# A change to a kernel

A Trainium2 kernel in raw Bass. Each change is traced through the code before it is run; then its result is given, and at the end why.

## The inputs

From the reference program:

~~~python
D_MODEL = 1024
BATCH = 1
SEQ = 512
DEPTH = 1
DEC_BATCH = 8
DEC_SEQ = 1
PAST_LEN = 4096
PAGE_SIZE = 128
D_MIX = D_MODEL
D_SSM = D_MIX // 2
D_GMLP = D_MIX - D_SSM
SSM_GROUP = 16
N_SSM_GROUPS = D_SSM // SSM_GROUP
SSM_STATE = 64
CHUNK = 128
N_GMLP_HEADS = 4
GMLP_HEAD = D_GMLP // N_GMLP_HEADS
N_EXPERT_GROUPS = 4
EXPERTS_PER_GROUP = 8
N_EXPERTS = N_EXPERT_GROUPS * EXPERTS_PER_GROUP
TOP_K_INNER = 2
D_EXPERT = D_MODEL // 2
D_IN = 2 * D_SSM + 2 * D_GMLP
EPS = 1e-6
DT_MIN = 1e-3
DT_MAX = 1e-1
kernel_name = 'hymba_s5_gmlp_hmoe_step'
~~~

The reference program's inputs, by name, type and shape:

~~~text
x_prompt: float32 [1, 512, 1024]
x_sample: float32 [8, 1, 1024]
state_ssm_re: float32 [1, 8, 32, 64]
state_ssm_im: float32 [1, 8, 32, 64]
norm1_g: float32 [1, 1024]
w_in: float32 [1, 1024, 2048]
lam_re: float32 [1, 32, 64]
lam_im: float32 [1, 32, 64]
log_dt: float32 [1, 32]
ssm_b_re: float32 [1, 32, 64, 16]
ssm_b_im: float32 [1, 32, 64, 16]
ssm_c_re: float32 [1, 32, 16, 64]
ssm_c_im: float32 [1, 32, 16, 64]
ssm_d: float32 [1, 32, 16]
gmlp_norm_g: float32 [1, 4, 128]
gmlp_w_s: float32 [1, 4, 128, 128]
gmlp_b_s: float32 [1, 4, 128]
out_norm_ssm_g: float32 [1, 512]
out_norm_gmlp_g: float32 [1, 512]
w_out: float32 [1, 1024, 1024]
norm2_g: float32 [1, 1024]
w_router_group: float32 [1, 1024, 4]
b_router_group: float32 [1, 4]
w_router_expert: float32 [1, 1024, 32]
b_router_expert: float32 [1, 32]
w_gate: float32 [1, 32, 1024, 512]
w_up: float32 [1, 32, 1024, 512]
w_down: float32 [1, 32, 512, 1024]
final_norm_g: float32 [1024]
~~~

## The kernel

This version passes the check below. Parts that the changes do not touch are left out, as marked.

~~~python
import itertools
import math
from contextlib import ExitStack
import concourse.bass as bass
from concourse import mybir
D = 1024
DS = 512
NP_, NS = 512, 8
NTOK = NP_ + NS
NT = 5
ROWS = [128, 128, 128, 128, NS]
KD = D // 128
NQ, NST = 16, 128
T = 4
NB = NP_ // T
# ... lines 16 to 20 left out
NG, EPG, NE = 4, 8, 32
DE = 512
# ... lines 23 to 36 left out
def build(nc, a, o):
    f32, i32, bf16 = mybir.dt.float32, mybir.dt.int32, mybir.dt.bfloat16
    ALU, ACT, AX = mybir.AluOpType, mybir.ActivationFunctionType, mybir.AxisListType
    ctx = ExitStack()
    with ctx:
        def sb(name, shape, dt=f32):
            return ctx.enter_context(nc.sbuf_tensor(name, shape, dt))
# ... lines 44 to 46 left out
        x2_d = nc.dram_tensor("x2_d", (NTOK, D), f32, kind="Internal").ap()
        y2_d = nc.dram_tensor("y2_d", (2 * NTOK, D), f32, kind="Internal").ap()
        mem = sb("mem", [128, ARENA + 24928])
# ... lines 50 to 64 left out
        def view(at, *shape):
            return at_word(ARENA + at, *shape)
        QT = at_word(0, NQ, 2, 160)
        MT = at_word(5120, NQ, 128)
        U = at_word(7168, NQ, UC)
# ... lines 70 to 105 left out
        sigT = cut(0, 4, NTOK)
# ... lines 107 to 120 left out
        hn2 = [cut(0, D), cut(2048, D)]
        x2 = view(12288, NT, D)
        gfb = view(18432, D)
        xg = view(19456, 2, DE)
        xgT = view(21504, 2, KD, C)
        hT = view(22528, 2, 4, C)
        yst = cut(0, 2, DE)
        y_kept = cut(1024, D)
        gated = cut(2048, 2, DE)
        sg, hh = gated, gated
        yin = ring[:, 6:9, :].rearrange("p s (c n) -> p (s c) n", n=D)
        ident = sb("ident", [128, 128])
        tiny = sb("tiny", [128, 96])
        ss = tiny[:, 34:66].rearrange("p (a n) -> p a n", a=4)
        fx = tiny[:, 66:71]
        epsc = tiny[:, 71:72]
        halfpi = tiny[:, 72:73]
        half_ss, half_mean, second = (tiny[:, 74 + k:75 + k] for k in range(3))
        row_base = tiny[:, 77:78]
        g2 = tiny[:, 84:92]
        st = sb("st", [128, 64])
        def early(at, *shape):
            return view(22368 + at, *shape)
        def small(at, *shape):
            return view(23808 + at, *shape)
# ... lines 146 to 154 left out
        tbl = small(0, NE, 2).bitcast(i32)
        tblx = small(64, NX + 1, 2).bitcast(i32)
        ig = small(100, 2).bitcast(i32)
        isc = small(102, 2).bitcast(i32)
        igx = small(104, 2).bitcast(i32)
        cw = small(106, 2, NT)
# ... lines 161 to 171 left out
        xxg = view(17408, DE)
        xyst = xxg
        xhT = view(23040, 4, C)
        xxgT = view(23296, KD, C)
        xsg = view(23296, DE)
        xhh = xsg
        xprod = view(17408, 2 * NT, NE)
        xtile = view(17728, 3, 2 * NT)
        xoh = as_bf16(view(17760, NT * (NX + 1))).rearrange("p (k x) -> p k x", k=2 * NT)
        xentry = as_bf16(view(17856, 2 * NT * (NX + 1))).rearrange("p (k x w) -> p k x w", k=2 * NT, w=2)
        xrow = view(18048, 4, NE)
        vi = sb("vi", [128, C])
        iot = vi[:, :]
        rank_at = early(1160, C)
        ids = view(18176, 4, 2 * NE)
        ohb = sb("ohb", [128, NT, 32], bf16)
        trib = sb("trib", [128, 128], bf16)
        oneb = sb("oneb", [128, 128], bf16)
        iof = iot[:, 0:NE]
# ... lines 191 to 201 stand in the diff
        x_in = [sem(f"x_in{u}") for u in range(2)]
        w_full = [sem(f"w_full{s}") for s in range(NSLOT)]
        pk_in, b_in, mid_in = map(sem, "pk_in b_in mid_in".split())
        st_out = sem("st_out")
        consts, ws_masked = sem("consts"), sem("ws_masked")
# ... lines 207 to 222 left out
        n2sq, n2rt, hn2_rdy, rest_in, x2T_ps, x2T_ev, lg_ps, lg_ev, wr_rdy, rt_rdy = map(
            sem, "n2sq n2rt hn2_rdy rest_in x2T_ps x2T_ev lg_ps lg_ev wr_rdy rt_rdy".split())
# ... lines 225 to 232 left out
        xg_in = [sem(f"xg_in{u}") for u in range(2)]
        y_out = [sem(f"y_out{u}") for u in range(2)]
        xgT_ps, xgT_ev, gu_ps, sg_rdy, h_done, hT_ps, hT_ev, dn_ps, y_cp = map(
            sem, "xgT_ps xgT_ev gu_ps sg_rdy h_done hT_ps hT_ev dn_ps y_cp".split())
        y_in = [sem(f"y_in{t}") for t in range(NT)]
        x2_out, zero_out, tokens_rdy, cw3_rdy, cw_ps, picks_rdy, rest_out, y_last = map(
            sem, "x2_out zero_out tokens_rdy cw3_rdy cw_ps picks_rdy rest_out y_last".split())
        f_acc, f_ps, f_sum, f_sq, f_rt, f_done, f_out = map(sem, "f_acc f_ps f_sum f_sq f_rt f_done f_out".split())
        block = ctx.enter_context(nc.Block())
# ... lines 242 to 250 stand in the diff
            UNITS += [(e, 0), (e, 1), (e - 1, 2)]
        UNITS += [(NE - 3, 2)] + [(e, j) for e in range(NE - 2, NE) for j in range(3)]
        def place_of(e, j):
            q = UNITS.index((e, j))
# ... lines 255 to 266 left out
        def u_copy(ql, e, half):
            ps = (psA, psB)[half]
            src = ps[32 * ql:32 * ql + 32, :, 0:256].rearrange("p (m h) (b j) -> p j m h b", h=2, j=T)[:, 3 - e]
            dst = U[32 * e:32 * e + 32, :, NS:NS + NB].rearrange("p (x l) (h b) -> p l x h b", l=4, h=2)[:, ql, 2 * half:2 * half + 2]
            return dst, src
        U_SAMPLE = {3: 0, 0: NS + NB}
        def u_sample(ql, e, half):
            at, ps = U_SAMPLE[e], (psA, psB)[half]
            src = ps[32 * ql:32 * ql + 32, :, 256:256 + NS].rearrange("p (m h) n -> p h m n", h=2)[:, 1]
            dst = U[32 * e:32 * e + 32, :, at:at + NS].rearrange("p (x l) n -> p l x n", l=4)[:, ql, 2 * half:2 * half + 2]
            return dst, src
        own = {0: psA[:, 2:4, :], 1: psB[:, 0:2, :], 2: psB[:, 2:4, :], 3: psA[:, 2:4, :], 4: psA[:, 0:2, :]}
        def stored(eng, n, u):
            if not isinstance(n, int) or n > 0:
                eng.wait_ge(y_out[u], n * 16)
        @block.sync
        def _(sp):
# ... lines 284 to 288 left out
            for t in range(NT):
                sp.dma_start(x2[0:ROWS[t], t, :], xsrc(t)).then_inc(x_in[t // 3], 16)
# ... lines 291 to 303 left out
            sp.wait_ge(consts, 5)
            sp.dma_start(y2_d[0:1024, :].rearrange("(a p) n -> p a n", p=128), zeros.unsqueeze(1).to_broadcast([128, 8, D])).then_inc(zero_out, 16)
            sp.dma_start(y2_d[1024:2 * NTOK, :], zeros[0:2 * NTOK - 1024]).then_inc(zero_out, 16)
# ... lines 307 to 312 left out
            def store_x2(n):
                t = ORDER[n]
                sp.wait_ge(o_ev, n + 1 if n < NT - 1 else NT + 1)
                sp.dma_start(x2_d[t * 128:t * 128 + ROWS[t], :], x2[0:ROWS[t], t, :]).then_inc(x2_out, 16)
            sp.wait_ge(s_ev, NH)
            sp.dma_start(g2, a["norm2_g"]).then_inc(rest_in, 16)
            sp.dma_start(brb[:, 0:NG], a["b_router_group"].to_broadcast([128, NG])).then_inc(rest_in, 16)
            sp.dma_start(brb[:, NG:], a["b_router_expert"].to_broadcast([128, NE])).then_inc(rest_in, 16)
            sp.wait_ge(mixb_rdy, 4)
            sp.dma_start(wr, a["w_router"]).then_inc(rest_in, 16)
# ... lines 323 to 337 left out
            sp.wait_ge(x2_out, 16 * NT)
            load(9)
            for q in range(NSLOT, 3 * NE):
# ... lines 341 to 343 left out
                elif j_old == 1:
                    sp.wait_ge(gu_ps, e_old + 1)
                else:
# ... lines 347 to 352 stand in the diff
                sp.dma_start(x2[0:ROWS[t], t, :], x2_d[t * 128:t * 128 + ROWS[t], :]).then_inc(y_in[t], 16)
            for t in LAST_ORDER[0:3]:
                residual(t)
            sp.wait_ge(rest_out, 1)
# ... lines 357 to 372 stand in the diff
            steps = [0]
            def link(ins):
                steps[0] += 1
                ins.then_inc(act_step, 1)
                act.wait_ge(act_step, steps[0])
# ... lines 378 to 383 left out
            def scale_x(k):
                act.wait_ge(in_k[IN_GROUP[k]], 32 * IN_GROUP.count(IN_GROUP[k]))
                A(xTg[:, k, :], xTg[:, k, :], ACT.Copy, scale=g1[:, k:k + 1]).then_inc(xg_rdy, 1)
# ... lines 387 to 393 left out
            A(sc[:, 3, :], sc[:, 0, :], ACT.Exp, scale=4.0)
            A(pw[:, 3], pw[:, 1], ACT.Sin, scale=TWO_PI_IN)
            A(pw[:, 4], pw[:, 1], ACT.Sin, scale=PI_IN).then_inc(trig_rdy, 1)
            for k in range(2, KD):
                scale_x(k)
            for t in range(NT):
                act.wait_ge(x_in[t // 3], X_ROWS[t // 3] * 16)
                ins = A(junk[t][0:ROWS[t]], x2[0:ROWS[t], t, :], ACT.Square, accum_out=st[0:ROWS[t], t:t + 1])
            link(ins)
            A(st[:, 8:13], st[:, 0:5], ACT.Sqrt, scale=1.0 / D, bias=epsc[:, :]).then_inc(rms_rdy, 1)
            act.wait_ge(diag_rdy, 1)
            for t in range(4):
                act.wait_ge(vb_ps, t + 1)
                A(vb[:, t, :], psA[:, t, :], ACT.Gelu, scale=st[:, 16 + t:17 + t]).then_inc(vb_ev, 1)
# ... lines 408 to 412 left out
            def squares(t):
                v = vb[:, t, :] if t < 4 else vbs[0:NS]
                for h in range(NH):
                    A(vsq[:, t, 128 * h:128 * h + 128] if t < 4 else vsq_s[h][0:NS], v[:, 128 * h:128 * h + 128], ACT.Square,
                      accum_out=st[0:ROWS[t], 24 + 4 * t + h:25 + 4 * t + h])
# ... lines 418 to 421 left out
            link(A(vbs[0:NS], vbs[0:NS], ACT.Gelu, scale=st[0:NS, 20:21]))
            squares(4)
            link(A(st[0:1, 63:64], st[0:1, 63:64], ACT.Copy))
            A(st[:, 24:44], st[:, 24:44], ACT.Sqrt, scale=1.0 / 128, bias=epsc[:, :]).then_inc(gr, 1)
            act.wait_ge(xa_ps, 2)
            act.wait_ge(consts, 3)
# ... lines 428 to 436 left out
            A(r0, r0, ACT.Sin, scale=TWO_PI_IN)
            A(r1, r1, ACT.Sin, scale=-TWO_PI_IN, bias=halfpi[:, :]).then_inc(rot_rdy, 1)
# ... lines 439 to 447 left out
            def decay(w):
                if w:
                    act.wait_ge(dec_used, w)
                A(dec[:, :, 1:NB], sc[:, 3, 4 * w:4 * w + 4].unsqueeze(2).to_broadcast([128, 4, NB - 1]), ACT.Copy).then_inc(dec_rdy, 1)
            act.wait_ge(consts, 2)
# ... lines 453 to 467 left out
            def square_b(m):
                act.wait_ge(yb_rdy, m + 1)
                A(sT[:, m, :], uT[:, m, :], ACT.Square).then_inc(sqb_rdy, 1)
# ... lines 471 to 482 left out
            def root_of_sums(ready):
                A(rrow.rearrange("p (a n) -> p a n", a=2), psA[:, 0:2, 0:HALF], ACT.Sqrt, scale=1.0 / DS, bias=epsc[:, :]).then_inc(ready, 1)
# ... lines 485 to 490 left out
            for m in range(4):
                act.wait_ge(ya_rdy, m + 1)
                A(sigT[:, m, :], mixA[:, m, :], ACT.Square).then_inc(sqa_rdy, 1)
# ... lines 494 to 496 left out
            def square(n, t):
# ... lines 498 to 501 left out
                A(hn2[n % 2][0:r], x2[0:r, t, :], ACT.Square, accum_out=ss[0:r, 0, t:t + 1]).then_inc(n2sq, 1)
                act.wait_ge(n2sq, n + 1)
                A(ss[0:r, 1, t:t + 1], ss[0:r, 0, t:t + 1], ACT.Sqrt, scale=1.0 / D, bias=epsc[0:r, :]).then_inc(n2rt, 1)
            def normed(n, t):
                r = ROWS[t]
                act.wait_ge(rt_rdy, n + 1 if n < NT - 1 else NT + 1)
                A(hn2[n % 2][0:r], x2[0:r, t, :], ACT.Copy, scale=ss[0:r, 3, t:t + 1]).then_inc(hn2_rdy, 1)
                act.wait_ge(hn2_rdy, n + 1)
                act.dma_start(hn2_d[t * 128:t * 128 + r, :], hn2[n % 2][0:r]).then_inc(hn2_out[n % 2], 16)
            def x2T_copy(n, t):
                act.wait_ge(x2T_ps, n + 1)
                r = ROWS[t]
# ... lines 514 to 531 left out
            A(hn2[0][:, 0:512], x2[:, 3, 0:512], ACT.Square, accum_out=half_ss).then_inc(n2sq, 1)
# ... lines 533 to 536 left out
            A(hn2[0][:, 512:1024], x2[:, 3, 512:1024], ACT.Square, accum_out=ss[:, 0, 3:4]).then_inc(n2sq, 1)
            act.wait_ge(n2sq, NT + 1)
            act.wait_ge(rt_rdy, NT)
            A(ss[:, 1, 3:4], ss[:, 0, 3:4], ACT.Sqrt, scale=1.0 / D, bias=half_mean).then_inc(n2rt, 1)
# ... lines 541 to 543 left out
            A(fx[:, 0:1], epsc[:, :], ACT.Silu)
# ... lines 545 to 553 left out
            def tile_step(s, i, u, before=True):
                ps, other = (psA, psB)[u], (psA, psB)[1 - u]
                x0 = act.value_load(xb[0:1, bass.ds(s, 1)], min_val=0, max_val=NX)
                x1 = act.value_load(xb[0:1, bass.ds(s + 1, 1)], min_val=0, max_val=NX)
# ... lines 558 to 586 left out
            A(fx[:, 0:1], epsc[:, :], ACT.Sqrt)
# ... lines 588 to 590 left out
            for h in range(2):
                A(y_kept[0:C, 512 * h:512 * h + 512], psA[64 * h:64 * h + 64, 3, :], ACT.Copy).then_inc(y_last, 1)
            act.wait_ge(dn_ps, NE)
            act.wait_ge(picks_rdy, 1)
# ... lines 595 to 610 stand in the diff
            steps = [0]
            def link(ins):
                steps[0] += 1
                ins.then_inc(dve_step, 1)
                dve.wait_ge(dve_step, steps[0])
            def tt(out, x, y, op):
                return V.tensor_tensor(out, x, y, op)
            def ts(out, x, s1, s2, op1, op2=None):
                return V.tensor_scalar(out, x, s1, s2, op1) if op2 is None else V.tensor_scalar(out, x, s1, s2, op1, op2)
            V.memset(epsc[:, :], EPS)
            V.memset(halfpi[:, :], math.pi / 2)
            link(V.memset(st[:, :], 1.0))
            V.memset(ss[:, :, :], 1.0).then_inc(ms_rdy, 1)
# ... lines 624 to 626 left out
            e5 = idx[:, 0:5].unsqueeze(1).to_broadcast([128, NQ, 5])
            by5 = lambda v: v.unsqueeze(2).to_broadcast([128, NQ, 5])
            dve.wait_ge(pk_in, 16)
            dve.wait_ge(dt_rdy, 1)
            dve.wait_ge(consts, 1)
# ... lines 632 to 647 left out
            link(V.reciprocal(c[12], c[8]))
# ... lines 649 to 671 left out
            k_r = c[14].unsqueeze(2).to_broadcast([128, NQ, 16])
            k_i = c[15].unsqueeze(2).to_broadcast([128, NQ, 16])
            cmul(Bc[:, 0], Bc[:, 1], k_r, k_i, Bb[:, 0], Bb[:, 1], prod1[:, :, 0, :], prod1[:, :, 1, :])
            Lb = lambda r: Lp[:, r, :, 0:T].unsqueeze(3).to_broadcast([128, NQ, T, 16])
            Bx = lambda r: Bc[:, r].unsqueeze(2).to_broadcast([128, NQ, T, 16])
            def input_map(r):
                link(tt(prod1, Lb(0), Bx(r), ALU.mult))
                link(tt(prod2, Lb(1), Bx(1 - r), ALU.mult))
                for g in range(2):
                    h = slice(64 * g, 64 * g + 64)
# ... lines 682 to 687 left out
            link(V.reciprocal(st[:, 16:21], st[:, 8:13]))
            tt(diag[0:NS, 4, 0:NS], ident[0:NS, 0:NS], st[0:NS, 20:21].to_broadcast([NS, NS]), ALU.mult)
            tt(diag[:, 0:4, :], ident[:, :].unsqueeze(1).to_broadcast([128, 4, 128]),
               st[:, 16:20].unsqueeze(2).to_broadcast([128, 4, 128]), ALU.mult).then_inc(diag_rdy, 1)
            dve.wait_ge(xg_rdy, KD)
            dve.wait_ge(rs_ps, 1)
            tt(hnT[:, :, NP_:NTOK], xTg[:, :, NP_:NTOK], psB[:, 1, 0:NS].unsqueeze(1).to_broadcast([128, KD, NS]),
               ALU.mult).then_inc(hn_rdy, 1)
            for k in range(KD):
                tt(hnT[:, k, 0:NP_], xTg[:, k, 0:NP_], psB[:, 0, :], ALU.mult).then_inc(hn_rdy, 1)
            b4 = c[10].unsqueeze(2).to_broadcast([128, NQ, NB])
# ... lines 699 to 712 left out
            dve.wait_ge(consts, 2)
# ... lines 714 to 727 left out
            dve.wait_ge(consts, 3)
# ... lines 729 to 754 left out
            dve.wait_ge(consts, 4)
# ... lines 756 to 791 left out
            for h in range(NH):
                dve.wait_ge(s_ps, NH)
                tt(sT[:, h, 0:NP_].rearrange("p (c i) -> p c i", c=4), psB[:, h, :].rearrange("p (c i) -> p c i", c=4),
                   bsb[:, h, :].unsqueeze(1).to_broadcast([128, 4, 128]), ALU.add).then_inc(s_ev, 1)
# ... lines 796 to 831 left out
            dve.wait_ge(rest_in, 16 * 4)
# ... lines 833 to 850 left out
            def root(n, t):
                r = ROWS[t]
                dve.wait_ge(n2rt, n + 1)
                V.reciprocal(ss[0:r, 3, t:t + 1], ss[0:r, 1, t:t + 1]).then_inc(rt_rdy, 1)
# ... lines 855 to 888 left out
            def place(n, t):
# ... lines 890 to 894 left out
                tt(row_oh[0:r, t], rank_at[0:r].unsqueeze(1).to_broadcast([r, 2, C]),
                   Wp[0:r, t, :].unsqueeze(2).to_broadcast([r, 2, C]), ALU.is_equal).then_inc(slot_rdy, 1)
            for n, t in enumerate(ORDER[0:4]):
                if t < 4:
                    dve.wait_ge(o_ps, n + 1)
                    dve.wait_ge(x_in[t // 3], X_ROWS[t // 3] * 16)
                    x2t = x2[:, t, :].rearrange("p (h n) -> p h n", h=2)
# ... lines 902 to 927 left out
            V.tensor_scalar(half_mean, half_ss, 1.0 / D, EPS, ALU.mult, ALU.add).then_inc(rt_rdy, 1)
# ... lines 929 to 932 left out
            def rows_of(out, ps, n):
# ... lines 934 to 937 left out
                link(V.tensor_scalar(less, row, float(2 * NTOK), float(-2 * NTOK), ALU.is_ge, ALU.mult))
# ... lines 939 to 943 left out
            tt(ex[:, :, 0:NG], LG[:, :, 0:NG], R(0).unsqueeze(2).to_broadcast([128, NT, NG]), ALU.subtract)
# ... lines 945 to 956 left out
            link(tt(over, W(Wp).unsqueeze(2).to_broadcast([128, 2 * NT, 8]), thr.unsqueeze(1).to_broadcast([128, 2 * NT, 8]), ALU.is_ge))
            link(V.tensor_reduce(W(Wq), over, AX.X, ALU.add))
            V.tensor_scalar(W(Wm), W(Wq), 0.5, None, ALU.is_lt)
            link(V.scalar_tensor_tensor(W(Wr), W(Wq), float(-C), W(Wp), ALU.mult, ALU.add))
            tt(row_oh.rearrange("p t j c -> p (t j) c"), rank_at.unsqueeze(1).to_broadcast([128, 2 * NT, C]),
               W(Wr).unsqueeze(2).to_broadcast([128, 2 * NT, C]), ALU.is_equal)
            link(tt(xprod, oh12.rearrange("p t j e -> p (t j) e"), d.unsqueeze(1).to_broadcast([128, 2 * NT, NE]), ALU.mult))
            first, tile = xtile[:, 0, :], xtile[:, 1, :]
            link(V.tensor_reduce(first, xprod, AX.X, ALU.add))
# ... lines 966 to 968 left out
            link(tt(xoh, iot[:, 0:NX + 1].unsqueeze(1).to_broadcast([128, 2 * NT, NX + 1]),
                    tile.unsqueeze(2).to_broadcast([128, 2 * NT, NX + 1]), ALU.is_equal))
            tt(xentry, xoh.unsqueeze(3).to_broadcast([128, 2 * NT, NX + 1, 2]),
               vals.rearrange("p t j w -> p (t j) w").unsqueeze(2).to_broadcast([128, 2 * NT, NX + 1, 2]), ALU.mult).then_inc(xslot_rdy, 1)
            def turned_rows(out, ps):
                by_half = lambda v: v.rearrange("p (h j) c -> p h j c", h=2)
                return tt(by_half(out), ps.rearrange("p (j h c) -> p h j c", h=2, c=C),
                          by_half(g2.unsqueeze(2).to_broadcast([128, KD, C])), ALU.mult)
# ... lines 977 to 992 left out
            def tile_step(s, u):
                ps, other = (psA, psB)[u], (psA, psB)[1 - u]
                x0 = dve.value_load(xb[0:1, bass.ds(s, 1)], min_val=0, max_val=NX)
                x1 = dve.value_load(xb[0:1, bass.ds(s + 1, 1)], min_val=0, max_val=NX)
# ... lines 997 to 1005 left out
            link(V.tensor_reduce(R(1), ex[:, :, 0:NG], AX.X, ALU.add))
            link(V.reciprocal(R(2), R(1)))
            link(V.tensor_scalar(R(3), ex[:, :, NG], 1.0, None, ALU.add))
            link(V.reciprocal(R(3), R(3)))
            link(tt(cw[:, 0, :], R(3), R(2), ALU.mult))
            link(tt(cw[:, 1, :], cw[:, 0, :], ex[:, :, NG], ALU.mult))
            left, part = of_last[:, 0], of_last[:, 1]
            by_e = lambda v: v.unsqueeze(3).to_broadcast([128, NT, 2, 2])
            link(tt(left, oh12[:, :, :, NE - 2:NE], by_e(Wm), ALU.mult))
            link(tt(left, left, by_e(cw.rearrange("p j t -> p t j")), ALU.mult))
# ... lines 1016 to 1021 left out
            tile_step(0, 0)
            dve.wait_ge(zero_out, 32)
            dve.wait_ge(tokens_rdy, 1)
            dve.wait_ge(cw_ps, 1)
# ... lines 1026 to 1034 stand in the diff
                tile_step(i * 2 + 1, 1)
                tile_step(i * 2 + 2, 0)
            tile_step(NE - 3, 1)
            xT_copy(NE - 1, 1)
            x0, x1, x2_ = (dve.value_load(xb[0:1, NE - 2 + k:NE - 1 + k], min_val=0, max_val=NX) for k in range(3))
            with dve.If(x0 < x1):
                further_xT(x0, psA)
            further(x0, x1, psA, psB, turned=True)
            dve.wait_ge(sg_rdy, NE - 1)
            V.tensor_tensor(hh[0:64, 0, :], sg[64:128, 0, :], psA[64:128, 1, :], ALU.mult).then_inc(h_done, 1)
# ... lines 1045 to 1081 stand in the diff
            steps = [0]
            def link(ins):
                steps[0] += 1
                ins.then_inc(pool_step, 1)
                pool.wait_ge(pool_step, steps[0])
            def tt(out, x, y, op):
                return G.tensor_tensor(out, x, y, op)
            link(G.memset(ident[:, :], 0.0))
            link(G.affine_select(out=ident[:, :], in_=ident[:, :], compare_op=ALU.not_equal, fill=1.0, base=0,
                                 pattern=[[-1, 128]], channel_multiplier=1))
            G.iota(idx, [[1, NB]], base=0, channel_multiplier=0, allow_small_or_imprecise_dtypes=True).then_inc(consts, 1)
            G.memset(ones_m, 1.0)
            G.memset(dec, 0.0)
            G.memset(QT, 0.0).then_inc(consts, 1)
            pool.wait_ge(ang_rdy, 1)
            G.memset(MT, 0.0)
            G.memset(U[:, :, 0:NS], 0.0)
            G.memset(U[:, :, NS + NB:UC], 0.0).then_inc(consts, 1)
            pool.wait_ge(mid_in, 64)
            G.affine_select(out=WT, in_=WT, compare_op=ALU.is_ge, fill=0.0, base=0,
                            pattern=[[0, NH], [1, 128]], channel_multiplier=-1).then_inc(ws_masked, 1)
            link(G.memset(trib[:, :], 1.0))
            G.memset(oneb[:, :], 1.0)
            G.affine_select(out=trib[:, :], in_=trib[:, :], compare_op=ALU.is_gt, fill=0.0, base=0,
                            pattern=[[1, 128]], channel_multiplier=-1)
            G.iota(iot, [[1, C]], base=0, channel_multiplier=0, allow_small_or_imprecise_dtypes=True).then_inc(iota_rdy, 1)
            pool.wait_ge(ptst_rdy, 1)
            pool.wait_ge(pk_in, 16)
            L1 = [Lp[:, i, :, 1].unsqueeze(1).to_broadcast([128, NS, NQ]) for i in range(2)]
# ... lines 1111 to 1113 left out
            tt(hnew[:, 1], L1[0], h0T[:, 1], ALU.mult)
            link(tt(part, L1[1], h0T[:, 0], ALU.mult))
            tt(hnew[:, 1], hnew[:, 1], part, ALU.add).then_inc(consts, 1)
            pool.wait_ge(m_ps, 1)
# ... lines 1118 to 1123 stand in the diff
            G.iota(at[:, :, :, 0], [[32, 2], [1, 16]], base=0, channel_multiplier=0, allow_small_or_imprecise_dtypes=True)
            G.iota(at[:, :, :, 1], [[32, 2], [-1, 16]], base=31, channel_multiplier=0, allow_small_or_imprecise_dtypes=True)
            for j in range(2):
                ins = G.iota(rowid[:, :, j], [[128, NT]], base=j * NTOK - EMPTY, channel_multiplier=1,
# ... lines 1128 to 1132 left out
            def gather(dst, rows_ap):
                return G.indirect_dma_start(out=dst, out_offset=None, in_=hn2_d.rearrange("t (h n) -> (t h) n", h=2),
                                            in_offset=bass.IndirectOffsetOnAxis(ap=rows_ap, axis=0),
                                            bounds_check=2 * NTOK - 1, oob_is_err=False)
            def scatter(src, rows_ap):
                return G.indirect_dma_start(out=y2_d.rearrange("t (h n) -> (t h) n", h=2),
                                            out_offset=bass.IndirectOffsetOnAxis(ap=rows_ap, axis=0),
                                            in_=src, in_offset=None, bounds_check=4 * NTOK - 1, oob_is_err=False)
# ... lines 1141 to 1144 left out
            def fetch_first(s):
                gather(xg[:, s, :], tbl[:, s, 0:1]).then_inc(xg_in[s], 16)
            def fetch(s, u):
                G.tensor_copy(ig[:, u:u + 1], tbl[:, bass.ds(s, 1), 0]).then_inc(ig_rdy, 1)
                wait_before(ig_rdy, s - 1)
                gather(xg[:, u, :], ig[:, u:u + 1]).then_inc(xg_in[u], 16)
            def store(s, n_stored, u):
                stored(pool, n_stored, u)
                G.tensor_copy(isc[:, u:u + 1], tbl[:, bass.ds(s, 1), 1]).then_inc(is_rdy, 1)
                wait_before(y_cp, s + 1)
                pool.wait_ge(is_rdy, s + 1)
                scatter(yst[:, u, :], isc[:, u:u + 1]).then_inc(y_out[u], 16)
            def fetch_further(x):
# ... lines 1158 to 1160 left out
                G.tensor_copy(igx[:, :], tblx[:, bass.ds(x, 1), :].rearrange("c t w -> c (t w)")).then_inc(xx_ig, 1)
# ... lines 1162 to 1169 left out
            def tile_step(s, i, u, before=True):
                pool.wait_ge(xgT_ps, s + 1)
                fetch(s + 2, u)
                x0, x1, x_next = (pool.value_load(xb[0:1, bass.ds(s + k, 1)], min_val=0, max_val=NX) for k in range(3))
                further(x0, x1)
                with pool.If(x1 < x_next):
                    fetch_further(x1)
                if before:
                    store(s - 1, i, 1 - u)
            fetch_first(0)
# ... lines 1180 to 1185 stand in the diff
            x_first = pool.value_load(xb[0:1, 1:2], min_val=0, max_val=NX)
            with pool.If(x_first > 0):
                fetch_further(0)
            tile_step(0, 0, 0, before=False)
# ... lines 1190 to 1197 left out
            further(x0, x1)
            with pool.If(x1 < x2_):
                fetch_further(x1)
            further(x1, x2_)
# ... lines 1202 to 1207 stand in the diff
                return nc.tensor.matmul(out, lhsT, rhs, start=start, stop=stop, skip_group_check=True)
            def tr(out, in_):
                p = in_.shape[0]
                b0 = in_.base_partition() if callable(in_.base_partition) else in_.base_partition
                return nc.tensor.transpose(out, in_, ident[b0:b0 + p, b0:b0 + p])
            def keep_busy(n, out=psB[:, 1, 0:128]):
                for k in range(n):
                    mm(out, ident[:, :], ident[:, :], True, True)
            pe.wait_ge(consts, 1)
            keep_busy(9)
            for k in range(KD):
                pe.wait_ge(xg_rdy, k + 1)
                if k == 7:
                    pe.wait_ge(consts, 2)
                    pe.wait_ge(diag_rdy, 1)
                    for t in range(4):
                        mm(psB[:, 0, 128 * t:128 * t + 128], ones_m, diag[:, t, :], True, True)
                    mm(psB[:, 1, 0:NS], ones_m[0:NS], diag[0:NS, 4, 0:NS], True, True).then_inc(rs_ps, 1)
                for t in range(4):
                    ins = mm(psA[:, t, :], xTg[:, k, 128 * t:128 * t + 128], as8(6)[:, k, :], k == 0, k == KD - 1)
                    if k == KD - 1:
                        ins.then_inc(vb_ps, 1)
            for k in range(KD):
                j = k % 4
                ins = mm(psB[32 * j:32 * j + NS, 2, :], xTg[:, k, NP_:NTOK], as8(6)[:, k, :], k < 4, k >= 4)
            ins.then_inc(vbp_ps, 1)
            def to_T(ps, b, w, m, halves, first=None):
                for k in range(KD):
                    if first:
                        pe.wait_ge(first, k + 2)
                    for j, (lo, hi) in enumerate(halves):
                        ins = mm(ps[:, b + j, 0:hi - lo], w[:, k, 128 * m:128 * m + 128], hnT[:, k, lo:hi], k == 0, k == KD - 1)
                return ins
            BLOCKS, EVEN = ((0, 256), (256, NTOK)), ((0, HALF), (HALF, NTOK))
# ... lines 1242 to 1260 left out
            for x in range(4):
                for r in range(3):
                    for j in range(4):
                        q = 4 * x + j
                        out = psA[32 * j:32 * j + 32, 3, 128 * x:128 * x + 128]
                        if r < 2:
                            ins = mm(out, PTst[:, q, r, 0, :], QT[:, q, r, 0:128], r == 0, False)
                        else:
                            ins = mm(out[:, 0:32], Dd[0:32, q, :], ident[0:32, 0:32], False, True)
            ins.then_inc(m_ps, 1)
            def v_wave(w):
                if w:
                    pe.wait_ge(v_used, w)
                for r in range(2):
                    for j in range(4):
                        ins = mm(by_pair(psB)[:, 4 * r + j, 0:YC], PT[:, 4 * w + j, r, :], U[:, 4 * w + j, NS:UC], True, True)
# ... lines 1277 to 1370 left out
            def count_before(n, t):
# ... lines 1372 to 1377 left out
                mm(out, trib[0:r, 0:r], ohb[0:r, t, :], n == 0, True).then_inc(pre_ps, 1)
# ... lines 1379 to 1500 left out
            def turn_rows(s):
                wait_before(xg_in[s % 2], (s // 2 + 1) * 16)
# ... lines 1503 to 1524 left out
            pe.wait_ge(xg_in[0], 16)
# ... lines 1526 to 1529 left out
            for n, (t, j) in enumerate(itertools.product(range(NT), range(2))):
                r = ROWS[t]
                ins = mm(psB[0:C, 3, 0:8], row_oh[0:r, t, j, :], cw3[0:r, t, j].rearrange("p e w -> p (e w)"), n == 0, n == 2 * NT - 1)
            ins.then_inc(cw_ps, 1)
            x0, x1 = tile_step(1, x0, x1)
            pe.wait_ge(picks_rdy, 1)
# ... lines 1536 to 1555 left out
            gate_up(psB[:, 1, :], xgT[:, 1], NE - 1, halfway=turn_h).then_inc(gu_ps, 1)
            pe.wait_ge(hT_ev, NE - 1)
            down(psA[:, 3, :], hT[:, 0], NE - 2).then_inc(dn_ps, 1)
            pe.wait_ge(h_done, NE)
# ... lines 1560 to 1584 stand in the diff
def kernel(**inputs):
    import numpy as np
    import concourse.bacc as bacc
# ... lines 1588 to 1593 left out
    halves = [by_row(given[n][0], KD).reshape(NE, 2, 4, 128, DE) for n in ("w_gate", "w_up")]
    given["w_gu"] = np.stack(halves, 2).transpose(0, 1, 4, 2, 3, 5).reshape(2 * NE, 128, UNIT)
# ... lines 1596 to 1600 left out
    given["x_T"] = x_all.T.reshape(KD, 128, NTOK)
    w_in = by_row(given["w_in"][0], KD)
    for j, n in enumerate(("w_xa", "w_ga", "w_ub")):
        given[n] = w_in[:, :, DS * j:DS * j + DS].transpose(1, 0, 2).reshape(128, UNIT)
    given["w_vb"] = w_in[:, :, 3 * DS:]
    given["w_out"] = given["w_out"][0].reshape(2, 4, 128, D).transpose(0, 2, 1, 3).reshape(2, 128, UNIT)
    def by_state(v):
        return v.reshape(NQ, 128).T
    dt = np.repeat(given["log_dt"][0].reshape(NQ, 2), NST // 2, axis=1)
# ... lines 1610 to 1625 left out
    outs = [nc.dram_tensor(f"out_{i}", s, mybir.dt.float32, kind="ExternalOutput").ap() for i, s in enumerate(_OUTS)]
# ... lines 1627 to 1632 left out
~~~

## The check

Each version is built for the chip and then run in the instruction-level simulator with its race detector on. The run must end, and the outputs must be finite and agree with the reference within bounds. A version can fail by a data race, a semaphore race, a deadlock, NaN or inf, wrong values, a read of memory that it has not written, or a refusal by the build. The simulator fills memory that was never written with NaN and refuses most reads of bytes that still belong to an earlier tile.

## Change 1, to the kernel above

~~~diff
--- before.py
+++ after.py
@@ -191,11 +191,16 @@
         xb = sb("xb", [1, NE + 1], i32)
         zeros = at_word(46656, D)
         ylast = y_kept[64:128]
-        picks = view(20480, NTOK)
+        picks = view(20480, NP_ + 32)
         tokens = cut(1024, NTOK)[64:128]
         of_last = small(1016, 2, NT, 2, 2)
         cw3 = as_bf16(small(1056, NT * 2 * 4)).rearrange("p (t j e w) -> p t j e w", t=NT, j=2, e=2)
         tok_cw = tiny[64:128, 92:96]
+        WQ = D // 4
+        xq, yq0, yq1, gfq = (view(16384 + WQ * k, WQ) for k in range(4))
+        cwq, sumq, rootq, scaleq = tiny[:, 20:22], tiny[:, 22:23], tiny[:, 23:24], tiny[:, 24:25]
+        same_row = st[:, 0:32]
+        quarter_rows = sb("quarter_rows", [128, 3], i32)
         psA = ctx.enter_context(nc.psum_tensor("psA", [128, 4, 512], f32))
         psB = ctx.enter_context(nc.psum_tensor("psB", [128, 4, 512], f32))
         in_k = [sem(f"in_k{k}") for k in range(KD // 2)]
@@ -242,9 +247,10 @@
         w_gu = a["w_gu"]
         w_dn = a["w_down"]
         ORDER = (0, 4, 1, 2, 3)
-        LAST_ORDER = (0, 1, 4, 2, 3)
-        LAST_PS = [psA[:, 0:2, :], psA[:, 2:4, :], psB[:, 0:2, :], psA[:, 0:2, :], psB[0:NS, 2:4, :]]
-        IN_PSUM = (0, 1)
+        LAST_ORDER = (0, 1, 2, 4, 3)
+        LAST_PS = [psA[:, 0:2, :], psA[:, 2:4, :], psB[:, 0:2, :], psB[:, 2:4, :], psA[:, 0, 0:D // 4]]
+        ROW_SUMS = psA[:, 1, 0:1]
+        IN_PSUM = (0, 3)
         PRIOR = {6: 2, 7: 3}
         UNITS = [(0, 0), (0, 1)]
         for e in range(1, NE - 2):
@@ -347,6 +353,11 @@
                     sp.wait_ge(dn_ps, e_old + 1)
                 load(q)
             sp.dma_start(gfb, a["final_norm_g"].unsqueeze(0).to_broadcast([128, D])).then_inc(rest_in, 16)
+            sp.wait_ge(tokens_rdy, 2)
+            for q in range(4):
+                at = slice(32 * q, 32 * q + NS)
+                sp.dma_start(gfq[at], a["final_norm_g"][WQ * q:WQ * q + WQ].unsqueeze(0).to_broadcast([NS, WQ])).then_inc(rest_in, 16)
+                sp.dma_start(xq[at], x2_d[NP_:NTOK, WQ * q:WQ * q + WQ]).then_inc(y_in[4], 16)
             sp.wait_ge(gu_ps, NE - 2)
             sp.wait_ge(dn_ps, NE - 2)
             def residual(t):
@@ -357,16 +368,18 @@
             for u in range(2):
                 sp.wait_ge(y_out[u], 16 * (NE // 2 - 1))
             for n, t in enumerate(LAST_ORDER):
+                if t == 4:
+                    continue
                 if n >= 3:
                     residual(t)
                 for c in range(2):
                     r0 = c * NTOK + t * 128
                     sp.dma_start(yin[0:ROWS[t], 2 * t + c, :], y2_d[r0:r0 + ROWS[t], :]).then_inc(y_in[t], 16)
-            for n, t in enumerate(LAST_ORDER):
-                sp.wait_ge(f_done, n + 1)
-                dst = o[0][0, t * 128:(t + 1) * 128, :] if t < 4 else o[1].rearrange("b l d -> (b l) d")
-                sp.dma_start(dst, x2[0:ROWS[t], t, :]).then_inc(f_out, 16)
-            sp.wait_ge(f_out, 16 * NT)
+            for t in range(4):
+                sp.wait_ge(f_done, t + 1 if t < 3 else NT)
+                sp.dma_start(o[0][0, t * 128:(t + 1) * 128, :], x2[:, t, :]).then_inc(f_out, 16)
+            sp.wait_ge(f_out, 16 * 4)
+            sp.wait_ge(y_out[0], 16 * (NE // 2))
         @block.scalar
         def _(act):
             A = nc.scalar.activation
@@ -595,16 +608,21 @@
             for h in range(2):
                 A(ylast[:, 512 * h:512 * h + 512], psB[64 * h:64 * h + 64, 3, :], ACT.Copy).then_inc(y_last, 1)
             for n, t in enumerate(LAST_ORDER):
-                r = ROWS[t]
+                if t == 4:
+                    act.wait_ge(f_sum, 3)
+                    A(yq0, xq, ACT.Square, accum_out=sumq).then_inc(f_sq, 1)
+                    act.wait_ge(f_ps, 5)
+                    A(rootq, ROW_SUMS, ACT.Sqrt, scale=1.0 / D, bias=epsc[:, :]).then_inc(f_rt, 1)
+                    continue
                 if t in IN_PSUM:
-                    act.wait_ge(f_ps, n + 1)
+                    act.wait_ge(f_ps, 1 if t == 0 else 6)
                     total = LAST_PS[t]
                 else:
-                    act.wait_ge(f_sum, n + 1 - len(IN_PSUM))
-                    total = x2[0:r, t, :].rearrange("p (a n) -> p a n", a=2)
-                A(yin[0:r, 2 * t, :].rearrange("p (a n) -> p a n", a=2), total, ACT.Square, accum_out=fx[0:r, t:t + 1]).then_inc(f_sq, 1)
+                    act.wait_ge(f_sum, n)
+                    total = x2[:, t, :].rearrange("p (a n) -> p a n", a=2)
+                A(yin[:, 2 * t, :].rearrange("p (a n) -> p a n", a=2), total, ACT.Square, accum_out=fx[:, t:t + 1]).then_inc(f_sq, 1)
                 act.wait_ge(f_sq, n + 1)
-                A(ss[0:r, 2, t:t + 1], fx[0:r, t:t + 1], ACT.Sqrt, scale=1.0 / D, bias=epsc[0:r, :]).then_inc(f_rt, 1)
+                A(ss[:, 2, t:t + 1], fx[:, t:t + 1], ACT.Sqrt, scale=1.0 / D, bias=epsc[:, :]).then_inc(f_rt, 1)
         @block.vector
         def _(dve):
             V = nc.vector
@@ -1026,9 +1044,14 @@
             V.tensor_copy(tok_cw[:, 0:2], tbl[0:C, NE - 2:NE, 0])
             link(V.tensor_reduce(tok_cw[:, 2:4], psB[0:C, 3, 0:8].rearrange("c (e w) -> c e w", e=2)[:, :, 0:3], AX.X, ALU.add))
             def picks_of(k):
-                return V.tensor_scalar(picks[64 * k:64 * k + 64], tokens, tok_cw[:, k:k + 1], tok_cw[:, 2 + k:3 + k], ALU.is_equal, ALU.mult)
+                return V.tensor_scalar(picks[64 * k:64 * k + 64, 0:NTOK], tokens, tok_cw[:, k:k + 1], tok_cw[:, 2 + k:3 + k], ALU.is_equal, ALU.mult)
             picks_of(0)
             picks_of(1).then_inc(picks_rdy, 1)
+            dve.wait_ge(tokens_rdy, 2)
+            V.tensor_reduce(same_row, ident[:, :].rearrange("p (q r) -> p r q", q=4), AX.X, ALU.add)
+            for q in range(4):
+                ins = V.tensor_copy(cwq[32 * q:32 * q + NS], cw[0:NS, :, 4])
+            ins.then_inc(picks_rdy, 1)
             tile_step(1, 1)
             tile_step(2, 0)
             with dve.Fori(1, NE // 2 - 2) as i:
@@ -1045,37 +1068,44 @@
             further(x1, x2_, psB, psA)
             dve.wait_ge(sg_rdy, NE)
             V.tensor_tensor(hh[0:64, 1, :], sg[64:128, 1, :], psB[64:128, 1, :], ALU.mult).then_inc(h_done, 1)
-            def add_rows(t):
-                r = ROWS[t]
-                dve.wait_ge(y_in[t], 48)
+            def add_rows(n, t):
+                dve.wait_ge(y_in[t], 48 if t < 4 else 64)
+                if t == 4:
+                    dve.wait_ge(xg_in[0], 16 * (NE // 2 + 1))
+                    dve.wait_ge(xg_in[1], 16 * (NE // 2 + 1))
+                acc, rows, by = ((x2[:, t, :], yin[:, 2 * t:2 * t + 2, :], cw[:, :, t]) if t < 4
+                                 else (xq, view(16384 + WQ, 2, WQ), cwq))
                 for j in range(2):
-                    ins = V.scalar_tensor_tensor(x2[0:r, t, :], yin[0:r, 2 * t + j, :], cw[0:r, j, t:t + 1], x2[0:r, t, :],
-                                                 ALU.mult, ALU.add)
+                    ins = V.scalar_tensor_tensor(acc, rows[:, j], by[:, j:j + 1], acc, ALU.mult, ALU.add)
                     if j == 0:
                         link(ins)
                 ins.then_inc(f_acc, 1)
-            for t in LAST_ORDER:
-                add_rows(t)
+            dve.wait_ge(picks_rdy, 2)
+            for n, t in enumerate(LAST_ORDER):
+                add_rows(n, t)
+            def halves(t):
+                return x2[:, t, :].rearrange("p (a n) -> p a n", a=2)
             def add_kept(n, t):
                 dve.wait_ge(f_ps, n + 1)
                 dve.wait_ge(f_acc, n + 1)
-                x2t = x2[0:ROWS[t], t, :].rearrange("p (a n) -> p a n", a=2)
-                tt(x2t, x2t, LAST_PS[t], ALU.add).then_inc(f_sum, 1)
+                total = halves(t) if t < 4 else xq
+                tt(total, total, LAST_PS[t], ALU.add).then_inc(f_sum, 1)
             def scaled(n, t):
-                r = ROWS[t]
-                total = LAST_PS[t] if t in IN_PSUM else x2[0:r, t, :].rearrange("p (a n) -> p a n", a=2)
                 dve.wait_ge(f_rt, n + 1)
-                link(V.reciprocal(ss[0:r, 3, t:t + 1], ss[0:r, 2, t:t + 1]))
-                V.scalar_tensor_tensor(x2[0:r, t, :].rearrange("p (a n) -> p a n", a=2), total, ss[0:r, 3, t:t + 1],
-                                       gfb[0:r].rearrange("p (a n) -> p a n", a=2), ALU.mult, ALU.mult).then_inc(f_done, 1)
-            dve.wait_ge(rest_in, 16 * 5)
-            for n in range(2):
-                scaled(n, n)
-            add_kept(2, LAST_ORDER[2])
-            for n in range(3, NT):
-                add_kept(n, LAST_ORDER[n])
-                scaled(n - 1, LAST_ORDER[n - 1])
-            scaled(NT - 1, LAST_ORDER[NT - 1])
+                link(V.reciprocal(ss[:, 3, t:t + 1], ss[:, 2, t:t + 1]))
+                V.scalar_tensor_tensor(halves(t), LAST_PS[t] if t in IN_PSUM else halves(t), ss[:, 3, t:t + 1],
+                                       gfb.rearrange("p (a n) -> p a n", a=2), ALU.mult, ALU.mult).then_inc(f_done, 1)
+            dve.wait_ge(rest_in, 16 * 9)
+            add_kept(1, 1)
+            scaled(0, 0)
+            add_kept(2, 2)
+            scaled(1, 1)
+            add_kept(3, 4)
+            scaled(2, 2)
+            dve.wait_ge(f_rt, 4)
+            link(V.reciprocal(scaleq, rootq))
+            V.scalar_tensor_tensor(xq, xq, scaleq, gfq, ALU.mult, ALU.mult).then_inc(f_done, 1)
+            scaled(4, 3)
         @block.gpsimd
         def _(pool):
             G = nc.gpsimd
@@ -1118,6 +1148,10 @@
             G.memset(H[:, :, :, NS:NS + 1], 0.0).then_inc(h0_rdy, 1)
             pool.wait_ge(s_ev, NH)
             G.memset(zeros, 0.0).then_inc(consts, 1)
+            pool.wait_ge(consts, 5)
+            for c in range(3):
+                for q in range(4):
+                    link(G.iota(quarter_rows[32 * q:32 * q + 32, c:c + 1], [[0, 1]], base=4 * (c * NTOK + NP_ if c < 2 else 0) + q, channel_multiplier=4))
             pool.wait_ge(st_out, 16 * 5)
             pool.wait_ge(rta_rdy, 1)
             at = rank_at.rearrange("p (g k i) -> p g k i", g=2, k=16)
@@ -1180,6 +1214,11 @@
             fetch_first(1)
             pool.wait_ge(lg_ps, NT)
             G.iota(tokens, [[2, NTOK]], base=0, channel_multiplier=0, allow_small_or_imprecise_dtypes=True).then_inc(tokens_rdy, 1)
+            pool.wait_ge(x2_out, 16 * NT)
+            pool.wait_ge(tokens_rdy, 1)
+            G.memset(view(16384, 4 * WQ), 0.0)
+            G.memset(picks[:, NTOK:NP_ + 32], 0.0)
+            G.memset(cwq, 0.0).then_inc(tokens_rdy, 1)
             pool.wait_ge(zero_out, 32)
             pool.wait_ge(tokens_rdy, 1)
             pool.wait_ge(xtbl_rdy, 1)
@@ -1202,6 +1241,17 @@
             with pool.If(x2_ > 0):
                 wait_before(xx_out, x2_ * 16)
             G.memset(igx[:, 0:1], 0).then_inc(rest_out, 1)
+            pool.wait_ge(tokens_rdy, 2)
+            for u in range(2):
+                pool.wait_ge(y_out[u], 16 * (NE // 2 - 1))
+            for c in range(2):
+                G.indirect_dma_start(out=(yq0, yq1)[c], out_offset=None, in_=y2_d.rearrange("t (q n) -> (t q) n", q=4),
+                                     in_offset=bass.IndirectOffsetOnAxis(ap=quarter_rows[:, c:c + 1], axis=0),
+                                     bounds_check=8 * NTOK - 1, oob_is_err=False).then_inc(xg_in[c], 16)
+            pool.wait_ge(f_done, 4)
+            G.indirect_dma_start(out=o[1].rearrange("b l (q n) -> (b l q) n", q=4),
+                                 out_offset=bass.IndirectOffsetOnAxis(ap=quarter_rows[:, 2:3], axis=0),
+                                 in_=xq, in_offset=None, bounds_check=4 * NS - 1, oob_is_err=False).then_inc(y_out[0], 16)
         @block.tensor
         def _(pe):
             def mm(out, lhsT, rhs, start, stop):
@@ -1560,25 +1610,35 @@
             h_T(psB[:, 2, :], hh[0:64, 1, :]).then_inc(hT_ps, 1)
             pe.wait_ge(hT_ev, NE)
             down(psB[:, 3, :], hT[:, 1], NE - 1).then_inc(dn_ps, 1)
-            def rest(t):
-                pe.wait_ge(f_acc, t + 1)
+            def rest(n, t):
+                pe.wait_ge(f_acc, n + 1)
                 for h in range(2):
                     mm(LAST_PS[t][:, h, :], ident[:, :], x2[:, t, 512 * h:512 * h + 512], True, False)
-            def kept(n, t):
-                for h in range(2):
+            def kept(n, t, halves=(0, 1)):
+                for h in halves:
                     if n == 0:
                         pe.wait_ge(y_last, 3 + h)
-                    ins = mm(LAST_PS[t][:, h, :], picks[:, 128 * t:128 * t + ROWS[t]], y_kept[:, 512 * h:512 * h + 512], t not in IN_PSUM, True)
+                    ins = mm(LAST_PS[t][:, h, :], picks[:, 128 * t:128 * t + 128], y_kept[:, 512 * h:512 * h + 512], t not in IN_PSUM, True)
+                return ins
+            def kept_quarters():
+                for q in range(4):
+                    ins = mm(LAST_PS[4][32 * q:32 * q + 32], picks[:, NP_:NP_ + 32], y_kept[:, WQ * q:WQ * q + WQ], True, True)
                 ins.then_inc(f_ps, 1)
-            rest(0)
+            rest(0, 0)
             pe.wait_ge(y_last, 2)
-            kept(0, 0)
-            rest(1)
-            kept(1, 1)
-            kept(2, LAST_ORDER[2])
-            kept(3, LAST_ORDER[3])
+            kept(0, 0).then_inc(f_ps, 1)
+            kept(1, 1).then_inc(f_ps, 1)
+            kept(2, 2).then_inc(f_ps, 1)
+            rest(4, 3)
             pe.wait_ge(f_done, 1)
-            kept(4, LAST_ORDER[4])
+            pe.wait_ge(tokens_rdy, 2)
+            kept_quarters()
+            kept(4, 3, (0,))
+            pe.wait_ge(f_sq, 4)
+            for q in range(4):
+                ins = mm(ROW_SUMS[32 * q:32 * q + 32], same_row, sumq, True, True)
+            ins.then_inc(f_ps, 1)
+            kept(4, 3, (1,)).then_inc(f_ps, 1)
 _NAMES = ['x_prompt', 'x_sample', 'x_T', 'w_xa', 'w_ga', 'w_ub', 'w_vb', 'pack', 'b_T', 'c_T', 'ws_T', 'gmlp_norm_g',
           'gmlp_b_s', 'w_out', 'norm2_g', 'w_router', 'b_router_group', 'b_router_expert', 'w_gu', 'w_down', 'final_norm_g']
 _OUTS = [(1, NP_, D), (NS, 1, D), (128, NQ), (128, NQ), (128, NS, NQ), (128, NS, NQ), (1, NS, 1, DS)]
~~~

### Trace

1. Hunks in order.
 - Views: `picks` becomes 544 words at 20480. `xq, yq0, yq1, gfq` take four 256-word views at 16384. `cwq, sumq, rootq, scaleq` take tiny 20:25, `same_row` takes st 0:32, and `quarter_rows` is new int32.
 - Order: `LAST_ORDER`, `LAST_PS`, `ROW_SUMS` and `IN_PSUM` change.
 - SP: four `gfq` and four `xq` loads are added (`rest_in`, `y_in[4]`). The t=4 loads and its store go, and a `y_out[0]` wait is added.
 - ACT: t=4 squares quarters and takes its root from `ROW_SUMS`.
 - DVE: `same_row`, `cwq`, a second `picks_rdy`, and a new tail order.
 - Pool: quarter iotas, memsets with `tokens_rdy` 2, two gathers on `xg_in`, and a scatter on `y_out[0]`.
 - PE: `kept_quarters`, row sums, and `f_ps` up to 6.

2. Addresses. `x2 = view(12288, NT, D)` puts t=4 at 16384..17408, exactly the four quarters. `xxg` starts at 17408 and `gfb` at 18432. `picks` ends at 21024, `xg` ends at 20480 and `xgT` starts at 21504. Other views in the left-out lines cannot be checked. The same holds for other uses of tiny 20:25 and for ARENA, so no space total can be formed. The named growth is 12 bytes per partition.

3. Is old x2 slot 4 still needed at the Pool memset? Pool waits `x2_out` 80, so all stores have read it. It also waits `lg_ps` NT, which follows slot 4's normalised rows. Some readers' lines are left out. SP's loads into `xq` and `gfq` wait `tokens_rdy` 2, set by the last of three memsets. Each Q7 core does its own shares in order, and completion needs all eight cores, so the earlier memsets are covered.

4. Row indices. For quadrant q and row r, column 0 is 4(512+r)+q, column 1 is 4(1032+r)+q and column 2 is 4r+q, taking the iota channel from the slice's start.
 - Column 1 at r=7 gives 4156+q, at most 4159 = `8 * NTOK - 1`. Rows r≥8 are dropped and keep the memset zero.
 - Column 0 at r=8..31 reads y2 rows 520..543, which are zeroed or scattered and so finite. There `cwq` is 0, from the Pool memset.
 - Column 2 has bound 31, so r≤7 writes all 32 output quarter rows once each, with no duplicate.

5. Are unused lanes finite? `xq` and `gfq` are memset. `picks[:, NTOK:NP_ + 32]` is memset, so matmul columns 520..543 add zero. `cwq` rows 32q..32q+7 get `cw[0:NS, :, 4]`, and `cw` was linked before. Lanes r≥8 stay zero and their root is sqrt(EPS), not zero. No NaN source is visible.

6. Row sums. `same_row[p, r]` sums ident over columns 32q+r, giving 1 where p mod 32 = r. The matmul has K=128, M=32, N=1. Output 32q+r is the sum of the four quarter sums of token r, in every quadrant. Scale 1/D is right for the full row. DVE's `picks_rdy` 2 wait before `add_rows`, followed by `f_acc` 5 to PE, covers `same_row`.

7. DMA counts.
 - `rest_in`: 4 earlier, `gfb` and 4 quarters make 9, so 144 is met.
 - `y_in[4]`: four `xq` loads make 64. `continue` skips the old loads, and `residual` is called for 0, 1, 2 and later 3, so the others reach 48.
 - `xg_in[u]`: 16 fetches and one gather make 17·16 = 272 = `16 * (NE // 2 + 1)`.
 - `y_out[0]`: 15 stores give 240, then the scatter gives 256, which SP waits for.

8. Can the new gather's increments meet PE's last wait of 256 on `xg_in`? Pool waits `y_out` 240 for both slots, so `store` of tile 29 has passed `wait_before(y_cp, ...)` and landed. The `y_cp` for 29 follows down(29). `UNITS` order puts down(29) after gate_up(30), which needs tile 30 turned, so slot 0 is settled. For slot 1, turning tile 31 before down(29) would settle it. DVE does `xT_copy(NE - 1, 1)` before h(30), which suggests that turn comes early. PE's deciding lines are left out, so this stays an open risk without a shown fault.

9. Do the y2 gathers see all scatters? `y_out` 240 on both slots covers tiles 0..29, and the further tiles are covered by Pool's own `wait_before(xx_out, x2_ * 16)`. The zero fill was waited on earlier as `zero_out` 32.

10. Tail by hand.
 - DVE posts `f_acc` 1..5 for 0, 1, 2, 4, 3 without needing PE.
 - PE: `rest(0,0)`, then `kept` gives `f_ps` 1, 2, 3, and `rest(4, 3)` needs `f_acc` 5.
 - DVE: `add_kept(1,1)` needs `f_ps` 2 and gives `f_sum` 1. `scaled(0,0)` needs `f_rt` 1 and gives `f_done` 1.
 - PE then passes `f_done` 1, and `kept_quarters` gives `f_ps` 4.
 - DVE: `add_kept(2,2)` gives `f_sum` 2, `scaled(1,1)` gives `f_done` 2, `add_kept(3, 4)` gives `f_sum` 3.
 - ACT squares `xq`, giving `f_sq` 4. PE row sums give `f_ps` 5, ACT root gives `f_rt` 4, and DVE finishes the quarters with `f_done` 4.
 - PE's last half gives `f_ps` 6, ACT gives `f_rt` 5, DVE gives `f_done` 5 = NT.

 No cycle appears. SP waits 1, 2, 3, 5 and Pool waits 4, which match.

11. PSUM banks. psA bank 0 is rewritten by quarters after `f_done` 1, when ACT and DVE are finished with t=0. `ROW_SUMS` in psA bank 1 is covered by the same wait. ACT reads it after `f_ps` 5 while PE writes only psB bank 3. `rest(4, 3)` writes psB 2:4 after `y_last` 4 (`3 + h` in `kept`), so ACT's copy of psB bank 3 is over. t=3 starts with `start` True in each bank, and its `kept` has `t not in IN_PSUM` False. The quarter matmuls with start lie in psA, and the Trainium skill confines clearing to the written bank and quadrants, so t=3's sums survive.

12. Reuse of `yq0` as ACT's square output: DVE read it in `add_rows`, before `f_sum` 3. The scatter reads `xq` after `f_done` 4, and nothing writes it later. Output starts at 0/32/64/96 with M=32 are legal column tiles. DVE copies start at quadrant bounds.

13. Weighing. No printed line shows a certain fault. The riskiest new access is the quarter gather into `yq0`/`yq1` on the reused `xg_in`. DVE's wait for 272 on both closes the data side, and the `y_out` 240 waits probably close the semaphore side. Unseen uses of tiny 20:25 and the PE turn order keep some doubt. The forecast is a pass.

Verdict before the run: it passes the check (chance of passing: 72 in 100).

### Result

The version passed the check. It also gave the right result on a Trainium2 chip.

## Why change 1 passed

A near version read memory that it had not written, or went out of bounds:

~~~text
RuntimeError: Attempt to read data for sbuf tensor mem (id: 6) accessed memory that's partially uninitialized
~~~

From that version to this one:

~~~diff
--- before.py
+++ after.py
@@ -1217,5 +1217,5 @@
             pool.wait_ge(x2_out, 16 * NT)
             pool.wait_ge(tokens_rdy, 1)
-            G.memset(view(16384, 3 * WQ), 0.0)
+            G.memset(view(16384, 4 * WQ), 0.0)
             G.memset(picks[:, NTOK:NP_ + 32], 0.0)
             G.memset(cwq, 0.0).then_inc(tokens_rdy, 1)
~~~

The easiest place to break is the unused lanes of the quarter layout. SP writes `gfq` only at `slice(32 * q, 32 * q + NS)`, 8 of each 32 partitions. The final `V.scalar_tensor_tensor(xq, xq, scaleq, gfq, ALU.mult, ALU.mult)` reads all 128. By the printed views, x2's slot 4 held only `ROWS[4]` = 8 rows there, so the other lanes cannot rely on earlier data.

`G.memset(view(16384, 4 * WQ), 0.0)` closes this: it covers `xq`, `yq0`, `yq1` and `gfq`, words 16384 to 17407. SP loads `gfq` only after `sp.wait_ge(tokens_rdy, 2)`, so the zeros cannot overwrite the weights.

The near version's `3 * WQ` stops at 17152, exactly where `gfq` begins, leaving 24 lanes per quadrant without a write. Its message says `mem` was "partially uninitialized"; it names no instruction, but the likely read is that last multiply. The deciding rule is the checker's refusal of bytes never written, and it comes from the message.

Those lanes feed only `xq` rows whose scatter indices exceed `bounds_check=4 * NS - 1` = 31, so the stored output would likely be the same on a chip (near version: not run there).

The trace in hindsight. The forecast was right. Step 5 decided it: `xq` and `gfq` are memset, the line whose shorter form fails; step 13 instead named the quarter gather as the riskiest access.

Step 8 is false in "`UNITS` order puts down(29) after gate_up(30)". The loop ends at e = 29, then `[(NE - 3, 2)]` puts (29, 2) before (30, 0). Its settling of slot 0 therefore lacks that support, and its view of slot 1 rested on left-out PE lines.

The recounts hold: 4159, 31, 144, 64, 272, 256, and `f_ps` 1 to 6. The pass with the race detector on answers, for the checker, the doubts about `xg_in` and about unseen uses of tiny 20:25; the printed lines alone do not prove either order.

To carry over. When a small tile is spread over quadrants and then processed on all 128 partitions, check that every operand, the loaded weights included, has its unused lanes written first, and that the memset's width reaches the last view.
